# A change to a kernel

A Trainium2 kernel in Tile for eight cores. Each change is traced through the code before it is run; then its result is given, and at the end why.

## The inputs

From the reference program:

~~~python
D_MODEL = 1024
BATCH = 1
SEQ = 512
DEPTH = 2
GRID_W = 64
CTX_LEN = 256
N_MIXERS = 3
N_MOD = 9
D_FF = 2816
MACARON_W = 0.5
NORM_EPS = 1e-6
NEG_INF = -1e9
DA_HEADS = 8
DA_HEAD_DIM = 64
DA_Q_BLOCK = 128
ROPE_BASE = 10000.0
ROPE_PAIRS = DA_HEAD_DIM // 4
NA_HEADS = 16
NA_HEAD_DIM = D_MODEL // NA_HEADS
NA_ROWS = 8
NA_COLS = 16
RW_HEAD = 64
RW_HEADS = D_MODEL // RW_HEAD
RW_DECAY_LORA = 64
RW_AAA_LORA = 64
RW_GATE_LORA = 160
RW_LN_EPS = 64e-5
kernel_name = 'hybrid_diffattn_natten_rwkv7_dit'
_drawn_inputs = setup_float32
def setup_float32(seed: int = 0) -> dict:
    key = jax.random.key(0)
    ks = iter(jax.random.split(key, 48))
    f32 = jnp.float32
    D, F = D_MODEL, D_FF
    n_a, n_b, n_c = [len(range(m, DEPTH, N_MIXERS)) for m in range(N_MIXERS)]
    def nrm(shape, scale):
        return jax.random.normal(next(ks), shape, f32) * scale
    def gain(shape):
        return 1.0 + nrm(shape, 0.05)
    return {
        'x': nrm((BATCH, SEQ, D), 1.0),
        'c': nrm((BATCH, D), 1.0),
        'ctx': nrm((BATCH, CTX_LEN, D), 1.0),
        'c_ctx': nrm((D,), 1.0),
        'ada_w': nrm((DEPTH, D, N_MOD * D), 0.5 * D ** -0.5),
        'ada_b': nrm((DEPTH, N_MOD * D), 0.02),
        'norm_g': gain((DEPTH, 6, D)),
        'ffn_w_in': nrm((DEPTH, 2, D, 2 * F), D ** -0.5),
        'ffn_w_out': nrm((DEPTH, 2, F, D), F ** -0.5),
        'da_w_in': nrm((n_a, D, 3 * D), D ** -0.5),
        'da_w_out': nrm((n_a, D, D), D ** -0.5),
        'da_lambda': nrm((n_a, 4, DA_HEAD_DIM), 0.1),
        'da_subln_g': gain((n_a, 2 * DA_HEAD_DIM)),
        'na_w_in': nrm((n_b, D, 3 * D), D ** -0.5),
        'na_w_out': nrm((n_b, D, D), D ** -0.5),
        'na_rpb': nrm((n_b, NA_HEADS, 2 * NA_ROWS - 1, 2 * NA_COLS - 1), 0.2),
        'rw_mu': jax.random.uniform(next(ks), (n_c, 6, D), f32),
        'rw_w_in': nrm((n_c, D, 3 * D), D ** -0.5),
        'rw_w_out': nrm((n_c, D, D), D ** -0.5),
        'rw_w0': jax.random.uniform(next(ks), (n_c, 2, D), f32, -6.0, -1.0),
        'rw_w1': nrm((n_c, 2, D, RW_DECAY_LORA), D ** -0.5),
        'rw_w2': nrm((n_c, 2, RW_DECAY_LORA, D), 0.1 * RW_DECAY_LORA ** -0.5),
        'rw_a0': nrm((n_c, 2, D), 0.1),
        'rw_a1': nrm((n_c, 2, D, RW_AAA_LORA), D ** -0.5),
        'rw_a2': nrm((n_c, 2, RW_AAA_LORA, D), RW_AAA_LORA ** -0.5),
        'rw_g1': nrm((n_c, D, RW_GATE_LORA), D ** -0.5),
        'rw_g2': nrm((n_c, RW_GATE_LORA, D), RW_GATE_LORA ** -0.5),
        'rw_k_k': 0.85 + nrm((n_c, D), 0.05),
        'rw_k_a': gain((n_c, D)),
        'rw_r_k': nrm((n_c, RW_HEADS, RW_HEAD), 0.1),
        'rw_ln_g': gain((n_c, D)),
        'rw_ln_b': nrm((n_c, D), 0.02),
    }
def setup_float32(seed=0):
    import zlib
    import numpy as np
    out = dict(_drawn_inputs(seed))
    spreads = {}
    factors = {'da_subln_g': 3.453, 'na_rpb': 5.283}
    for name, (base, spread) in spreads.items():
        noise = np.random.default_rng([zlib.crc32(name.encode()), seed]).standard_normal(out[name].shape)
        drawn = base * np.exp(spread * noise) if base else spread * noise
        out[name] = __import__('jax').numpy.asarray(drawn.astype(out[name].dtype))
    for name, factor in factors.items():
        out[name] = (out[name] * factor).astype(out[name].dtype)
    return out
def setup_inputs():
    return {k: jnp.asarray(v).astype(jnp.bfloat16) for k, v in setup_float32(0).items()}
~~~

## The kernel

This version passes the check below. Parts that the changes do not touch are left out, as marked.

~~~python
import math
import numpy as np
import ml_dtypes
import concourse.bass as bass
from concourse import mybir
FP = mybir.dt.float32
BF = mybir.dt.bfloat16
ACT = mybir.ActivationFunctionType
ALU = mybir.AluOpType
AX = mybir.AxisListType
GROUPS = [list(range(8))]
EPS = 1e-6
FSH = 352
# ... lines 14 to 21 left out
def _rope_tables():
    t = np.arange(512)
    pos = np.stack([t // 64, t % 64], axis=0).astype(np.float32)
# ... lines 25 to 27 left out
    for p in range(128):
        axis, pair = (p % 64) // 32, p % 16
        ang = pos[axis] * freq[pair]
# ... lines 31 to 47 left out
                w[kc - c + 15, c, k] = 1.0
            else:
                w[31, c, k] = -1e9
    return w.reshape(32, 2048)
class Kern:
    def __init__(self, tc, ins, outs):
        self.tc, self.nc, self.ins, self.out = tc, tc.nc, ins, outs[0]
    def exchange(self, out, in_, stream, **pat):
        with self.tc.collective(replica_groups=GROUPS, shared_outs=[out], sems=1, stream=stream) as cc:
# ... lines 57 to 97 stand in the diff
        src = self.ins["ffn_w_in"][l, i].rearrange("(k p) f -> p k f", p=128)
# ... lines 99 to 123 stand in the diff
        n = 3 * nw
        ps = self.ps.tile([128, 16, 2], FP, name="adaps", tag="st")
        for i in range(n):
            for k in range(8):
                o = 128 * (i % 3)
# ... lines 129 to 134 stand in the diff
            out=M, in0=every[:].rearrange("p r n t -> p (r n) t"),
            in1=bias.unsqueeze(2).to_broadcast([128, 8 * n, 2]), op=ALU.add)
        return mi
    def derive(self, l, s, coef):
        nc, M, g = self.nc, self.M[l], self.gT
        A = self.cp.tile([128, 8, 2], FP, name=f"A{l}{s}")
        G = self.cp.tile([128, 8, 2], FP, name=f"G{l}{s}")
        m = lambda j: M[:, 8 * j : 8 * j + 8, :]
        gb = lambda j: g[:, 6 * l + j, :].unsqueeze(2).to_broadcast([128, 8, 2])
        nc.vector.scalar_tensor_tensor(out=A[:], in0=m(3 * s + 1), scalar=1.0, in1=gb(2 * s), op0=ALU.add, op1=ALU.mult)
        nc.vector.scalar_tensor_tensor(out=G[:], in0=m(3 * s + 2), scalar=coef, in1=gb(2 * s + 1), op0=ALU.mult, op1=ALU.mult)
        return A, m(3 * s), G
    def table(self, name, after):
        with self.tc.issue_after(after.ins), self.tc.high_priority():
            self.tab = self.nc.scalar.preload_act_table_set(name)
    def act(self, **k):
        i = self.nc.scalar.activation(**k)
        if self.tab is not None:
            self.tc.add_manual_dep(i.ins, self.tab.ins.name, mybir.DependencyInfo(mybir.DependencyClass.NoSync, mybir.DependencyReason.DATA), reason="table order")
        return i
    def rsqrt(self, out, ms, scale, tag):
        n = ms.shape[-1]
        l = self.sp.tile([128, n], FP, name="lnm", tag="lnm" + tag)
        self.act(out=l[:], in_=ms, func=ACT.Ln, scale=scale, bias=self.eps[:])
        return self.act(out=out, in_=l[:], func=ACT.Exp, scale=-0.5)
    def rstd(self, sq, n, tag):
        nc = self.nc
        ss = self.ps.tile([128, 512], FP, name="ss", tag="st")
        for k in range(8):
            nc.tensor.matmul(ss[:, 0:n], self.ones1024[:], sq[:, k, :], start=(k == 0), stop=(k == 7))
        r = self.sp.tile([128, n], BF, name="rstd", tag="rstd" + tag)
        self.last_exp = self.rsqrt(r[:], ss[:, 0:n], 1.0, tag)
        return r[:].unsqueeze(1).to_broadcast([128, 8, n])
    def bc(self, v, t, n):
        return v[:, :, t : t + 1].to_broadcast([128, 8, n])
    def pre(self, st, A):
        nc, h, n, t = self.nc, st["h"], st["n"], st["t"]
        nm = st["name"]
        with self.tc.high_priority():
            sq = self.sp.tile([128, 8, n], BF, name="sq", tag="sq" + nm)
            self.act(out=sq[:], in_=h[:], func=ACT.Square)
            ha = self.sp.tile([128, 8, n], BF, name="ha", tag="ha" + nm)
            nc.vector.tensor_tensor(out=ha[:], in0=h[:], in1=self.bc(A, t, n), op=ALU.mult)
            rb = self.rstd(sq, n, nm)
            nc.vector.tensor_tensor(out=ha[:], in0=ha[:], in1=rb, op=ALU.mult)
            u = self.sp.tile([128, 8, n], BF, name="u", tag="u" + nm, bufs=1)
            ui = nc.vector.tensor_tensor(out=u[:], in0=ha[:], in1=st["B"][st["s"]][:], op=ALU.add)
            ug = self.xp.tile([128, 8, 8, n], BF, name="ug", tag="ug" + nm)
            self.exchange(ug[:], u[:], nm, repeat="R p k f -> S p R k f")
        return ug, ui
    def post(self, st, y, G):
        nc, h, n, t = self.nc, st["h"], st["n"], st["t"]
        nm = st["name"]
        with self.tc.high_priority():
            sq = self.sp.tile([128, 8, n], BF, name="sq", tag="sq" + nm)
            self.act(out=sq[:], in_=y, func=ACT.Square)
            yg = self.sp.tile([128, 8, n], BF, name="yg", tag="ha" + nm)
            nc.vector.tensor_tensor(out=yg[:], in0=y, in1=self.bc(G, t, n), op=ALU.mult)
# ... lines 193 to 199 stand in the diff
        o, m = FCH[c]
# ... lines 201 to 235 stand in the diff
            n, t, nm = st["n"], st["t"], st["name"]
            bx = self.sp.tile([128, 8, n], BF, name="Bx", tag="Bx" + nm)
            self.nc.gpsimd.tensor_copy(bx[:], self.bc(self.mods[s][1], t, n))
            st["B"][s] = bx
    def silu_table(self):
# ... lines 241 to 287 stand in the diff
            self.nc.tensor.matmul(ps, w[:, k, s, :], ug[:, :, k, :], start=(k == 0), stop=(k == 7))
    def proj_V(self, V, slot, w, ug, n):
        nc = self.nc
        g = 128 // n
        nch = 8 // g
        ps = self.ps.tile([128, 4, 128], FP, name="vps", tag="y")
        for i in range(nch):
            for k in range(8):
                for q in range(g):
                    nc.tensor.matmul(ps[n * q : n * q + n, i, :], ug[:, g * i + q, k, :], w[:, k, 2, :], start=(k == 0), stop=(k == 7))
        nc.scalar.copy(out=V[:, slot : slot + nch, :], in_=ps[:, 0:nch, :])
    def window_V(self, V, slot, w, ug):
        nc = self.nc
        ps = self.ps.tile([128, 512], FP, name="vT", tag="y")
        self.proj_T(ps[:], w, 2, ug, 512)
        vw = self.ap.tile([128, 4, 8, 32], BF, name="vw", tag="vw")
        src = ps[:].rearrange("p (r c) -> p r c", r=8)
        for b in range(4):
            eng = nc.vector.tensor_copy if b % 2 else nc.scalar.copy
            eng(out=vw[:, b], in_=src[:, :, WIN0[b] : WIN0[b] + 32])
        pt = self.ps.tile([128, 8, 128], BF, name="vt", tag="st")
        flat = vw[:].rearrange("p b r c -> p (b r c)")
        for j in range(8):
            nc.tensor.transpose(pt[:, j, :], flat[:, 128 * j : 128 * j + 128], self.ident[:])
        nc.vector.tensor_copy(V[:, slot : slot + 8, :], pt[:])
    def out_proj(self, st, og, wo, y):
        nc, n = self.nc, st["n"]
        for r in range(8):
            for d in range(8):
# ... lines 317 to 329 stand in the diff
        self.act(out=raw[:], in_=ps, func=ACT.Copy, scale=scale)
        rot = self.ps.tile([128, 512], FP, name="rot", tag="y")
        nc.tensor.matmul(rot[:], self.perm[:], raw[:], start=True, stop=True)
        t1 = self.sp.tile([128, 512], BF, name="t1", tag="t1", bufs=1)
        nc.vector.tensor_tensor(out=t1[:], in0=raw[:], in1=self.cos[:], op=ALU.mult)
        t2 = self.sp.tile([128, 512], FP, name="t2", tag="t2", bufs=1)
        nc.vector.tensor_tensor(out=t2[:], in0=rot[:], in1=self.sin[:], op=ALU.mult)
# ... lines 337 to 371 stand in the diff
        ss = self.sp.tile([128, nt], FP, name="oss", tag="oss" + nm)
        for t in range(nt):
            sq = self.sp.tile([128, 128], BF, name="osq", tag="osq")
            self.act(out=sq[:], in_=O[:, 128 * t : 128 * t + 128], func=ACT.Square, accum_out=ss[:, t : t + 1])
        r = self.sp.tile([128, nt], FP, name="orstd", tag="orstd" + nm)
        self.last_exp = self.rsqrt(r[:], ss[:], 1.0 / 128, "o" + nm)
        ob = self.sp.tile([128, nt, 128], BF, name="obn", tag="obn" + nm, bufs=1)
# ... lines 379 to 401 stand in the diff
        kT = self.ap.tile([128, 768], BF, name="kT", tag="kT")
        qTc = self.ap.tile([128, 256], BF, name="qTc", tag="qTc")
        qTx = self.ap.tile([128, 512], BF, name="qTx", tag="qTx")
        V = self.ap.tile([128, 10, 128], BF, name="V", tag="V")
        ugc = sc["ug"]
        ps = self.ps.tile([128, 2, 512], FP, name="big", tag="big")
        self.proj_T(ps[:, 0, 0:256], w, 1, ugc, 256)
# ... lines 409 to 483 stand in the diff
        qT = self.ap.tile([128, 4, 8, 16], BF, name="qT", tag="qTx")
        V = self.ap.tile([128, 10, 128], BF, name="V", tag="V")
        ugc = sc["ug"]
# ... lines 487 to 493 stand in the diff
        self.proj_T(ps[:, 0, :], w, 1, ugx, 512)
        self.proj_T(ps[:, 1, :], w, 0, ugx, 512)
        nc.vector.tensor_copy(kT[:, 256:768], ps[:, 0, :])
# ... lines 497 to 516 stand in the diff
        rp = self.cp.tile([32, 32], BF, name="rp")
        nc.vector.memset(rp[:], 1.0)
        nc.sync.dma_start(out=rp[0:30, 0:31], in_=self.ins["na_rpb"][0].rearrange("h a b -> (h a) b")[bass.ds(pid * 30, 30), :])
        pt = self.ps.tile([32, 32], BF, name="rpt", tag="st")
        nc.tensor.transpose(pt[:], rp[:], self.ident[0:32, 0:32])
        rpT = self.cp.tile([32, 32], BF, name="rpT")
        nc.vector.tensor_copy(rpT[:], pt[:])
        oh = self.wp.tile([32, 2048], BF, name="oh", tag="ada", bufs=3)
        nc.sync.dma_start(out=oh[:], in_=nc.inline_tensor(_bf(_window_onehot()), name="window_onehot")[:])
        tt = self.wp.tile([32, 2048], BF, name="tt", tag="ada", bufs=3)
        for i in range(4):
            ps = self.ps.tile([128, 512], FP, name="ohp", tag="y")
            nc.tensor.matmul(ps[0:32, :], rpT[:], oh[:, 512 * i : 512 * i + 512], start=True, stop=True)
            nc.scalar.copy(out=tt[:, 512 * i : 512 * i + 512], in_=ps[0:32, :])
# ... lines 531 to 533 left out
        self.bias = self.cp.tile([128, 4, 2, 256], BF, name="bias")
        for r in range(8):
            for h in range(2):
                nc.sync.dma_start(
                    out=self.bias[16 * r : 16 * r + 16, :, h, :],
                    in_=T[h].rearrange("(b c) a k -> c b (a k)", b=4)[:, :, 32 * (7 - r) : 32 * (15 - r)])
    def da_consts(self):
        nc, ins, cp = self.nc, self.ins, self.cp
        self.perm = cp.tile([128, 128], BF, name="perm")
        nc.sync.dma_start(out=self.perm[:], in_=nc.inline_tensor(_bf(_perm()), name="rope_perm")[:])
        cos, sin = _rope_tables()
        self.cos = cp.tile([128, 512], BF, name="cos")
        nc.sync.dma_start(out=self.cos[:], in_=nc.inline_tensor(_bf(cos), name="rope_cos")[:])
        self.sin = cp.tile([128, 512], BF, name="sin")
        nc.sync.dma_start(out=self.sin[:], in_=nc.inline_tensor(_bf(sin), name="rope_sin")[:])
        lv = cp.tile([128, 4, 64], BF, name="lv")
        nc.sync.dma_start(out=lv[:], in_=ins["da_lambda"][0].partition_broadcast(128))
        sg = cp.tile([128, 1], BF, name="sg")
        nc.sync.dma_start(out=sg[:], in_=ins["da_subln_g"][0].rearrange("(p o) -> p o", o=1))
        self.subg = cp.tile([128, 1], FP, name="subg")
        nc.vector.tensor_scalar(out=self.subg[:], in0=sg[:], scalar1=1.0 - LAM_INIT, scalar2=None, op0=ALU.mult)
        lp = cp.tile([128, 2, 64], FP, name="lp")
        nc.vector.tensor_tensor(out=lp[:], in0=lv[:, 0:4:2, :], in1=lv[:, 1:4:2, :], op=ALU.mult)
        ls = cp.tile([128, 2], FP, name="ls")
        nc.vector.tensor_reduce(out=ls[:], in_=lp[:], axis=AX.X, op=ALU.add)
        le = cp.tile([128, 2], FP, name="le")
        self.act(out=le[:], in_=ls[:], func=ACT.Exp)
        self.lam = cp.tile([128, 1], FP, name="lam")
        nc.vector.scalar_tensor_tensor(out=self.lam[:], in0=le[:, 0:1], scalar=LAM_INIT, in1=le[:, 1:2], op0=ALU.add, op1=ALU.subtract)
    def run(self):
        tc, nc, ins = self.tc, self.nc, self.ins
        MS = bass.MemoryType
        import contextlib
        with contextlib.ExitStack() as es:
            pool = lambda name, bufs, **k: es.enter_context(tc.tile_pool(name=name, bufs=bufs, **k))
# ... lines 569 to 571 left out
            self.sp = pool("s", 2)
# ... lines 573 to 577 left out
    def body(self):
        tc, nc, ins, cp = self.tc, self.nc, self.ins, self.cp
        self.pid = pid = nc.partition_id()
        self.tab = nc.scalar.preload_act_table_set("natural_log_exp_and_others")
        crow = cp.tile([16, 128], BF, name="crow")
        nc.sync.dma_start(out=crow[0:8, :], in_=ins["c"][0].rearrange("(k p) -> k p", p=128))
        nc.sync.dma_start(out=crow[8:16, :], in_=ins["c_ctx"].rearrange("(k p) -> k p", p=128))
        self.ident = cp.tile([128, 128], BF, name="ident")
        nc.sync.dma_start(out=self.ident[:], in_=nc.inline_tensor(_bf(np.eye(128)), name="identity")[:])
        self.plan_loads()
        self.need(("ada", "p", 0))
        xr = self.xp.tile([64, 1024], BF, name="xr", tag="hgx")
        nc.scalar.dma_start(out=xr[:], in_=ins["x"][0])
        cr = self.xp.tile([32, 1024], BF, name="cr", tag="hgc")
        nc.scalar.dma_start(out=cr[:], in_=ins["ctx"][0])
        grow = cp.tile([96, 128], BF, name="grow")
        nc.scalar.dma_start(out=grow[:], in_=ins["norm_g"].rearrange("l j (k p) -> (l j k) p", p=128))
        brow = cp.tile([72, 2, 128], BF, name="brow")
        nc.scalar.dma_start(out=brow[:], in_=ins["ada_b"].rearrange("l (m p) -> m l p", p=128))
# ... lines 597 to 601 left out
        for nm, n in (("c", 32), ("x", 64)):
            self.hm[nm] = []
            for i in range(1):
                t = cp.tile([128, 8, 3, n], BF, name=f"hm{nm}{i}")
                nc.gpsimd.memset(t[:], 0.0)
                self.hm[nm].append(t)
        crs = cp.tile([16, 128], BF, name="crs")
        ce = cp.tile([16, 128], FP, name="ce")
        self.act(out=ce[:], in_=crow[:], func=ACT.Exp, scale=-1.0)
        nc.vector.tensor_scalar(out=ce[:], in0=ce[:], scalar1=1.0, scalar2=None, op0=ALU.add)
        nc.vector.reciprocal(out=ce[:], in_=ce[:])
        nc.vector.tensor_tensor(out=crs[:], in0=ce[:], in1=crow[:], op=ALU.mult)
        pt = self.ps.tile([128, 16], BF, name="cps", tag="st")
        nc.tensor.transpose(pt[:], crs[:], self.ident[0:16, 0:16])
        self.cT = cp.tile([128, 8, 2], BF, name="cT")
        nc.vector.tensor_copy(self.cT[:].rearrange("p k t -> p t k"), pt[:].rearrange("p (t k) -> p t k", t=2))
        self.gT = cp.tile([128, 12, 8], FP, name="gT")
        pt = self.ps.tile([128, 96], BF, name="gps", tag="st")
        nc.tensor.transpose(pt[:], grow[:], self.ident[0:96, 0:96])
        nc.vector.tensor_copy(self.gT[:].rearrange("p j k -> p (j k)"), pt[:])
        bT = cp.tile([128, 2, 72], FP, name="bT")
        for l in range(2):
            pt = self.ps.tile([128, 72], BF, name="bps", tag="st")
            nc.tensor.transpose(pt[:], brow[:, l, :], self.ident[0:72, 0:72])
# ... lines 626 to 632 stand in the diff
            n = st["n"]
            pt = self.ps.tile([128, 8, 64], BF, name="hps", tag="st")
            for k in range(8):
                nc.tensor.transpose(pt[:, k, 0:n], row[:, 128 * k : 128 * k + 128], self.ident[0:n, 0:n])
            st["h"] = self.sp.tile([128, 8, n], FP, name="h", tag="h" + st["name"], bufs=1)
            nc.vector.tensor_copy(st["h"][:], pt[:, :, 0:n])
# ... lines 639 to 661 stand in the diff
        for k in range(8):
            o = 64 * (k // 4)
            nc.tensor.transpose(pt[o : o + 64, k % 4, :], hb[:, k, :], self.ident[:])
        ob = self.sp.tile([128, 512], BF, name="ob", bufs=1)
        nc.vector.tensor_copy(ob[:], pt[:].rearrange("p k f -> p (k f)"))
        oe = self.xp.tile([128, 8, 512], BF, name="oe", tag="ugx")
        self.exchange(oe[:], ob[:], "x", repeat="R p f -> S p R f")
        dst = self.out[0].rearrange("(r t) (h f) -> h t r f", r=8, h=2)
        for h, eng in ((0, nc.sync), (1, nc.scalar)):
            eng.dma_start(out=dst[h], in_=oe[64 * h : 64 * h + 64, :, :])
def kernel(tc, ins, outs):
    Kern(tc, ins, outs).run()
~~~

## The check

Each version is built for the chip and then run in the instruction-level simulator with its race detector on. The run must end, and the outputs must be finite and agree with the reference within bounds. A version can fail by a data race, a semaphore race, a deadlock, NaN or inf, wrong values, a read of memory that it has not written, or a refusal by the build. The simulator fills memory that was never written with NaN and refuses most reads of bytes that still belong to an earlier tile. Tile gives a tile its slot at its first write; tiles of one tag take their slots in the order in which the code first writes them, while other ready work may be reordered; a deadlock over slots is found when the kernel is built.

## Change 1, to the kernel above

~~~diff
--- before.py
+++ after.py
@@ -57,41 +57,58 @@
             inc = cc.remote_dma_broadcast_einops(out, in_, remote_sem=cc.sems[0], **pat)
             cc.wait_inc(cc.sems[0], inc, acquire=[out])
     def plan_loads(self):
-        self.todo, self.have, self.gate = [], {}, None
-        for l in range(2):
-            name = ("da", "na")[l]
-            if l == 0:
-                self.plan_ada("p", 0, 0, 384)
-            self.plan_win(l, 0)
-            self.plan_wout(l, 0)
-            if l == 0:
-                self.plan_ada("q", 0, 3072, 768)
-            self.plan_attn(name, l)
-            self.plan_win(l, 1)
-            if l == 0:
-                self.plan_ada("r", 1, 0, 1152)
-            self.plan_wout(l, 1)
+        self.todo, self.have, self.gate, self.slots, self.tag_of = [], {}, None, {}, {}
+        self.plan_ada("p", 0, 0, 384)
+        self.plan_win(0, 0)
+        self.plan_wout(0, 0)
+        self.plan_ada("q", 0, 3072, 768)
+        self.plan_qkv("da", 0)
+        self.plan_win(0, 1)
+        self.plan_wo("da", 0)
+        self.plan_wout(0, 1)
+        self.plan_ada("r", 1, 0, 1152)
+        self.plan_win(1, 0)
+        self.plan_wout(1, 0)
+        self.plan_qkv("na", 1)
+        self.plan_wo("na", 1)
+        self.plan_win(1, 1)
+        self.plan_wout(1, 1)
     def plan(self, key, shape, tag, bufs, pieces):
+        self.slots.setdefault(tag, bufs)
         def first():
+            self.slots[tag] -= 1
+            self.tag_of[key] = tag
             self.have[key] = self.wp.tile(shape, BF, name=tag, tag=tag, bufs=bufs)
-        for i, (kb, f) in enumerate(pieces):
-            self.todo.append((key, kb, first if i == 0 else None, f))
-    def pop(self):
-        key, kb, first, f = self.todo.pop(0)
+        for i, f in enumerate(pieces):
+            self.todo.append((key, tag, first if i == 0 else None, f))
+    def pop(self, i=0):
+        key, tag, first, f = self.todo.pop(i)
         if first:
             first()
-        o, i = f(self.have[key])
-        d = self.nc.sync.dma_start(out=o, in_=i)
+        o, src = f(self.have[key])
+        d = self.nc.sync.dma_start(out=o, in_=src)
         if self.gate is not None:
-            self.tc.add_manual_dep(d.ins, self.gate.ins.name, mybir.DependencyInfo(mybir.DependencyClass.Sync, mybir.DependencyReason.DATA), reason="weight load behind an exchange")
-        return kb
-    def burst(self, inst, kb):
+            self.tc.add_manual_dep(d.ins, self.gate.ins.name, mybir.DependencyInfo(mybir.DependencyClass.Sync, mybir.DependencyReason.DATA), reason="paced weight load")
+    def tick(self, inst, n=1):
         self.gate = inst
-        while kb > 0 and self.todo:
-            kb -= self.pop()
+        for _ in range(n):
+            seen = set()
+            for i, (key, tag, first, f) in enumerate(self.todo):
+                if key not in seen and (first is None or (self.slots[tag] > 0 and tag not in seen)):
+                    self.pop(i)
+                    break
+                seen |= {key, tag}
+            else:
+                return
+    def done(self, *keys):
+        for k in keys:
+            self.slots[self.tag_of[k]] += 1
     def need(self, *keys):
-        while any(t[0] in keys for t in self.todo):
-            self.pop()
+        while True:
+            i = next((i for i, t in enumerate(self.todo) if t[0] in keys), None)
+            if i is None:
+                break
+            self.pop(i)
         r = [self.have[k] for k in keys]
         return r if len(r) > 1 else r[0]
     def plan_win(self, l, i):
@@ -99,25 +116,26 @@
         pc = []
         for k in range(0, 8, 4):
             for s in range(2):
-                pc.append((352, lambda t, s=s, k=k: (t[:, k : k + 4, s, :], src[:, k : k + 4, bass.ds(self.pid * FSH + s * 2816, FSH)])))
+                pc.append(lambda t, s=s, k=k: (t[:, k : k + 4, s, :], src[:, k : k + 4, bass.ds(self.pid * FSH + s * 2816, FSH)]))
         self.plan(("win", l, i), [128, 8, 2, FSH], "win", 2, pc)
     def plan_wout(self, l, i):
         src = self.ins["ffn_w_out"][l, i].rearrange("(r j) d -> j r d", j=FSH)
         for c, (o, n) in enumerate(FCH):
             self.plan(("wout", l, i, c), [128, 8, 1024], "wout", 5, [
-                (n * 4, lambda t, h=h, o=o, n=n: (t[0:n, 2 * h : 2 * h + 2, :], src[o : o + n, 2 * h : 2 * h + 2, :])) for h in range(4)])
-    def plan_attn(self, name, l):
+                lambda t, h=h, o=o, n=n: (t[0:n, 2 * h : 2 * h + 2, :], src[o : o + n, 2 * h : 2 * h + 2, :]) for h in range(4)])
+    def plan_qkv(self, name, l):
         src = self.ins[name + "_w_in"][0].rearrange("(k p) f -> p k f", p=128)
         self.plan(("wqkv", l), [128, 8, 3, 128], "wqkv", 1, [
-            (512, lambda t, s=s: (t[:, :, s, :], src[:, :, bass.ds(self.pid * 128 + s * 1024, 128)])) for s in range(3)])
+            lambda t, s=s: (t[:, :, s, :], src[:, :, bass.ds(self.pid * 128 + s * 1024, 128)]) for s in range(3)])
+    def plan_wo(self, name, l):
         srco = self.ins[name + "_w_out"][0].rearrange("(r p) d -> p r d", p=128)
         self.plan(("wo", l), [128, 8, 1024], "wout", 5, [
-            (512, lambda t, h=h: (t[:, 2 * h : 2 * h + 2, :], srco[:, 2 * h : 2 * h + 2, :])) for h in range(4)])
+            lambda t, h=h: (t[:, 2 * h : 2 * h + 2, :], srco[:, 2 * h : 2 * h + 2, :]) for h in range(4)])
     def plan_ada(self, tag, l, off, per):
         src = self.ins["ada_w"][l].rearrange("(k p) f -> p k f", p=128)
         for j in range(0, per, 384):
             self.plan(("ada", tag, j // 384), [128, 8, 384], "ada", 3, [
-                (384, lambda t, j=j, k=k: (t[:, k : k + 4, :], src[:, k : k + 4, bass.ds(self.pid * per + off + j, 384)])) for k in (0, 4)])
+                lambda t, j=j, k=k: (t[:, k : k + 4, :], src[:, k : k + 4, bass.ds(self.pid * per + off + j, 384)]) for k in (0, 4)])
     def ada_mm(self, nw, tag, bias, M):
         nc = self.nc
         ws = [self.need(("ada", tag, j)) for j in range(nw)]
@@ -129,6 +147,7 @@
                 nc.tensor.matmul(ps[:, i, :], ws[i // 3][:, k, o : o + 128], self.cT[:, k, :], start=(k == 0), stop=(k == 7))
         mine = self.cp.tile([128, n, 2], FP, name="adam" + tag)
         mi = nc.vector.tensor_copy(mine[:], ps[:, 0:n, :])
+        self.done(*[("ada", tag, j) for j in range(nw)])
         every = self.cp.tile([128, 8, n, 2], FP, name="adae" + tag)
         self.exchange(every[:], mine[:], "m", repeat="R p n t -> S p R n t")
         nc.vector.tensor_tensor(
@@ -193,7 +212,7 @@
             rb = self.rstd(sq, n, nm)
             nc.vector.tensor_tensor(out=yg[:], in0=yg[:], in1=rb, op=ALU.mult)
             nc.vector.tensor_tensor(out=h[:], in0=h[:], in1=yg[:], op=ALU.add)
-    def ffn_in(self, st, ug, w, c):
+    def ffn_in(self, st, ug, w, c, half=None):
         nc, n, nm = self.nc, st["n"], st["name"]
         N = 8 * n
         hm = self.hm[nm][0]
@@ -201,35 +220,41 @@
         ps = self.ps.tile([128, 2, 512], FP, name="big", tag="big")
         for s in range(2):
             for k in range(8):
-                nc.tensor.matmul(ps[0:m, s, 0:N], w[:, k, s, o : o + m], ug[:, :, k, :], start=(k == 0), stop=(k == 7))
+                mm = nc.tensor.matmul(ps[0:m, s, 0:N], w[:, k, s, o : o + m], ug[:, :, k, :], start=(k == 0), stop=(k == 7))
+            if half and s == 0:
+                half()
+            if s or nm == "x":
+                self.tick(mm)
         sa = self.sp.tile([128, N], BF, name="sa", tag="sa" + nm)
         self.last_silu = self.act(out=sa[0:m, :], in_=ps[0:m, 0, 0:N], func=ACT.Silu)
-        hi = nc.vector.tensor_tensor(
+        nc.vector.tensor_tensor(
             out=hm[0:m, :, c, :], in0=ps[0:m, 1, 0:N].rearrange("p (r f) -> p r f", r=8),
             in1=sa[0:m, :].rearrange("p (r f) -> p r f", r=8), op=ALU.mult)
         if c < 2:
             return None
         hg = self.xp.tile([128, 8, 3, n], BF, name="hg", tag="hg" + nm)
         self.exchange(hg[:], hm[:], nm, rearrange="R p S c f -> S p R c f")
-        return hg, hi
+        return hg
     def ffn_out(self, st, hg, w, y, lo, hi):
         nc, n = self.nc, st["n"]
         for j in range(lo, hi):
             c, r = divmod(j, 8)
             m = FCH[c][1]
             for d in range(8):
-                nc.tensor.matmul(y[:, d, 0:n], w[c][0:m, r, 128 * d : 128 * d + 128], hg[0:m, r, c, :],
+                mm = nc.tensor.matmul(y[:, d, 0:n], w[c][0:m, r, 128 * d : 128 * d + 128], hg[0:m, r, c, :],
                                  start=(j == 0 and d == 0), stop=(j == 23 and d == 7))
+            if j % 8 == 3:
+                self.tick(mm)
     def new_y(self):
         return self.ps.tile([128, 8, 64], FP, name="y", tag="y")
-    def start(self, st, s, kb=None):
+    def start(self, st, s, ticks=0):
         if st["s"] == s:
             return
         st["s"] = s
         A, B, _ = self.mods[s]
         st["ug"], ui = self.pre(st, A)
-        if kb is not None:
-            self.burst(ui, kb)
+        if ticks:
+            self.tick(ui, ticks)
     def prep(self, s, sts):
         self.mods[s] = self.derive(s[0], s[1], 1.0 if s[1] == 1 else 0.5)
         for st in sts:
@@ -241,47 +266,42 @@
         self.table("silu_and_others", self.last_exp)
     def exp_table(self):
         self.table("natural_log_exp_and_others", self.last_silu)
-    def ffn(self, sc, sx, s, nxt, kbs, c_started=False, mid=None, late=None):
+    def ffn(self, sc, sx, s, nxt, ticks=1, hgc=None, x_first=False, mid=None, late=None):
         l, i = s[0], s[1] // 2
         w_in = self.need(("win", l, i))
-        hgc = None
-        if not c_started:
-            if sc is None:
-                self.start(sx, s, kbs[0])
-                self.silu_table()
-            else:
-                for c in range(3):
-                    if c == 1:
-                        self.start(sx, s, kbs[0])
-                        self.silu_table()
-                    hgc = self.ffn_in(sc, sc["ug"], w_in, c)
-        else:
-            hgc = c_started
-            self.start(sx, s, kbs[0])
+        def start_x():
+            self.start(sx, s, ticks)
             self.silu_table()
-        if hgc:
-            self.burst(hgc[1], kbs[1])
+        if sc is None or hgc or x_first:
+            start_x()
+        if sc is not None and not hgc:
+            for c in range(3):
+                hgc = self.ffn_in(sc, sc["ug"], w_in, c, start_x if c == 0 and not x_first else None)
         for c in range(3):
             hgx = self.ffn_in(sx, sx["ug"], w_in, c)
-        self.burst(hgx[1], kbs[2])
+        self.done(("win", l, i))
         self.exp_table()
         if mid:
             mid()
-        w_out = self.need(*[("wout", l, i, c) for c in range(3)])
+        wk = [("wout", l, i, c) for c in range(3)]
+        w_out = self.need(*wk)
         G = self.mods[s][2]
         if sc is not None:
             y = self.new_y()
-            self.ffn_out(sc, hgc[0], w_out, y, 0, 24)
+            self.ffn_out(sc, hgc, w_out, y, 0, 24)
         yx = self.new_y()
-        self.ffn_out(sx, hgx[0], w_out, yx, 0, 7)
+        self.ffn_out(sx, hgx, w_out, yx, 0, 8)
+        self.done(wk[0])
         if sc is not None:
             self.post(sc, y[:, :, 0 : sc["n"]], G)
         if late:
             late()
-        self.ffn_out(sx, hgx[0], w_out, yx, 7, 16)
+        self.ffn_out(sx, hgx, w_out, yx, 8, 16)
+        self.done(wk[1])
         if sc is not None:
             self.start(sc, nxt)
-        self.ffn_out(sx, hgx[0], w_out, yx, 16, 24)
+        self.ffn_out(sx, hgx, w_out, yx, 16, 24)
+        self.done(wk[2])
         self.post(sx, yx[:], G)
     def proj_T(self, ps, w, s, ug, N):
         for k in range(8):
@@ -317,13 +337,6 @@
                 nc.tensor.matmul(y[:, d, 0:n], wo[:, r, 128 * d : 128 * d + 128], og[:, r, :],
                                  start=(r == 0 and d == 0), stop=(r == 7 and d == 7))
         return y[:, :, 0:n]
-    def transpose_P(self, p, nch):
-        nc = self.nc
-        pt = self.ps.tile([128, 6, 128], BF, name="pt", tag="st")
-        for c in range(nch):
-            nc.tensor.transpose(pt[:, c, :], p[:, 128 * c : 128 * c + 128], self.ident[:])
-        pts = self.sp.tile([128, 6, 128], BF, name="pts", tag="pts")
-        return pt, pts
     def rope(self, ps, scale, dst):
         nc = self.nc
         raw = self.sp.tile([128, 512], BF, name="raw", tag="raw", bufs=1)
@@ -337,35 +350,47 @@
         nc.vector.tensor_tensor(out=dst, in0=t1[:], in1=t2[:], op=ALU.add)
     def da_scores(self, qT, qo, kT, nk):
         nc = self.nc
-        ps_, sums = [], []
+        ps_ = []
+        sm = self.sp.tile([128, 2], FP, name="sm", tag="sm")
+        nm = self.sp.tile([128, 2], FP, name="nmax", tag="nmax")
         for j in range(2):
             S = self.ps.tile([128, 1024], FP, name="big", tag="big")
             lo = slice(64 * j, 64 * j + 64)
             for a in range(0, nk, 512):
                 b = min(a + 512, nk)
-                nc.tensor.matmul(S[:, a:b], qT[lo, qo : qo + 128], kT[lo, a:b], start=True, stop=True)
-            nm = self.sp.tile([128, 1], FP, name="nmax", tag="nmax")
-            nc.vector.tensor_reduce(out=nm[:], in_=S[:, 0:nk], axis=AX.X, op=ALU.max, negate=True)
-            p = self.sp.tile([128, 768], BF, name="p", tag="p")
-            sm = self.sp.tile([128, 1], FP, name="sm", tag="sm")
-            self.act(out=p[:, 0:nk], in_=S[:, 0:nk], func=ACT.Exp, bias=nm[:], scale=1.0, accum_out=sm[:])
+                mm = nc.tensor.matmul(S[:, a:b], qT[lo, qo : qo + 128], kT[lo, a:b], start=True, stop=True)
+            nc.vector.tensor_reduce(out=nm[:, j : j + 1], in_=S[:, 0:nk], axis=AX.X, op=ALU.max, negate=True)
+            p = self.sp.tile([128, 768], BF, name="p", tag="p%d" % j)
+            self.act(out=p[:, 0:nk], in_=S[:, 0:nk], func=ACT.Exp, bias=nm[:, j : j + 1], scale=1.0, accum_out=sm[:, j : j + 1])
             ps_.append(p)
-            sums.append(sm)
-        c0 = self.sp.tile([128, 1], FP, name="c0", tag="c0")
-        c1 = self.sp.tile([128, 1], FP, name="c1", tag="c1")
-        nc.vector.reciprocal(out=c0[:], in_=sums[0][:])
-        nc.vector.reciprocal(out=c1[:], in_=sums[1][:])
-        nc.vector.tensor_tensor(out=c1[:], in0=c1[:], in1=self.lam[:], op=ALU.mult)
-        nc.vector.tensor_scalar(out=ps_[1][:, 0:nk], in0=ps_[1][:, 0:nk], scalar1=c1[:], scalar2=None, op0=ALU.mult)
+        self.tick(mm)
+        c = self.sp.tile([128, 2], FP, name="cs", tag="cs")
+        nc.vector.reciprocal(out=c[:], in_=sm[:])
+        nc.vector.tensor_scalar(out=ps_[1][:, 0:nk], in0=ps_[1][:, 0:nk], scalar1=c[:, 1:2], scalar2=self.lam[:], op0=ALU.mult, op1=ALU.mult)
         pc = self.sp.tile([128, 768], BF, name="pc", tag="pc")
-        nc.vector.scalar_tensor_tensor(out=pc[:, 0:nk], in0=ps_[0][:, 0:nk], scalar=c0[:], in1=ps_[1][:, 0:nk], op0=ALU.mult, op1=ALU.subtract)
+        nc.vector.scalar_tensor_tensor(out=pc[:, 0:nk], in0=ps_[0][:, 0:nk], scalar=c[:, 0:1], in1=ps_[1][:, 0:nk], op0=ALU.mult, op1=ALU.subtract)
         return pc
-    def da_values(self, pc, V, nch, O, oo):
-        nc = self.nc
-        pt, pts = self.transpose_P(pc, nch)
+    def turn(self, pc, nch, eng=None):
+        nc = self.nc
+        pt = self.ps.tile([128, 8, 128], BF, name="pt", tag="st")
+        for c in range(nch):
+            nc.tensor.transpose(pt[:, c, :], pc[:, 128 * c : 128 * c + 128], self.ident[:])
+        pts = self.sp.tile([128, 8, 128], BF, name="pts", tag="pts")
         nc.scalar.copy(out=pts[:, 0:nch, :], in_=pt[:, 0:nch, :])
+        return pts
+    def da_values(self, pts, V, nch, O, oo):
+        nc = self.nc
         for c in range(nch):
             nc.tensor.matmul(O[:, oo : oo + 128], pts[:, c, :], V[:, c, :], start=(c == 0), stop=(c == nch - 1))
+    def pipeline(self, scores, n, nch, values, hooks={}):
+        pcs = [scores(0), scores(1)] if n > 1 else [scores(0)]
+        for t in range(n):
+            pts = self.turn(pcs[t], nch)
+            if t + 2 < n:
+                pcs.append(scores(t + 2))
+            if t in hooks:
+                hooks[t]()
+            values(t, pts)
     def da_norm(self, st, O):
         nc, n, nm = self.nc, st["n"], st["name"]
         nt = 8 * n // 128
@@ -379,23 +404,21 @@
         for t in range(nt):
             nc.vector.tensor_scalar(out=ob[:, t, :], in0=O[:, 128 * t : 128 * t + 128], scalar1=r[:, t : t + 1], scalar2=None, op0=ALU.mult)
         return ob
-    def da_send(self, st, ob, kb):
+    def da_send(self, st, ob):
         nc, n, nm = self.nc, st["n"], st["name"]
         nt = 8 * n // 128
         pt = self.ps.tile([128, 4, 128], BF, name="opt", tag="st")
         for t in range(nt):
             nc.tensor.transpose(pt[:, t, :], ob[:, t, :], self.ident[:])
         om = self.sp.tile([128, 8, n], BF, name="om", tag="om" + nm, bufs=1)
-        omi = nc.vector.tensor_scalar(out=om[:].rearrange("p r f -> p (r f)"), in0=pt[:, 0:nt, :].rearrange("p t q -> p (t q)"), scalar1=self.subg[:], scalar2=None, op0=ALU.mult)
-        og = self.gather_o(st, om)
-        self.burst(omi, kb)
-        return og
+        nc.vector.tensor_scalar(out=om[:].rearrange("p r f -> p (r f)"), in0=pt[:, 0:nt, :].rearrange("p t q -> p (t q)"), scalar1=self.subg[:], scalar2=None, op0=ALU.mult)
+        return self.gather_o(st, om)
     def gather_o(self, st, om):
         n, nm = st["n"], st["name"]
         og = self.xp.tile([128, 8, n], BF, name="og", tag="og" + nm)
         self.exchange(og[:], om[:], nm, rearrange="R p S f -> S p R f")
         return og
-    def diff_attention(self, sc, sx, s, nxt, kbs):
+    def diff_attention(self, sc, sx, s, nxt):
         nc = self.nc
         G = self.mods[s][2]
         w = self.need(("wqkv", 0))
@@ -409,75 +432,71 @@
         self.proj_T(ps[:, 1, 0:256], w, 0, ugc, 256)
         nc.vector.tensor_copy(kT[:, 0:256], ps[:, 0, 0:256])
         self.act(out=qTc[:], in_=ps[:, 1, 0:256], func=ACT.Copy, scale=0.125)
-        self.start(sx, s, kbs[0])
+        self.start(sx, s, 2)
         self.proj_V(V, 0, w, ugc, 32)
         Oc = self.ps.tile([128, 512], FP, name="O", tag="y")
-        pcs = [self.da_scores(qTc, 128 * t, kT, 256) for t in range(2)]
-        for t in range(2):
-            self.da_values(pcs[t], V, 2, Oc, 128 * t)
+        self.pipeline(lambda t: self.da_scores(qTc, 128 * t, kT, 256), 2, 2, lambda t, p: self.da_values(p, V, 2, Oc, 128 * t))
         obc = self.da_norm(sc, Oc)
         ugx = sx["ug"]
         ps = self.ps.tile([128, 2, 512], FP, name="big", tag="big")
         self.proj_T(ps[:, 0, :], w, 1, ugx, 512)
         self.proj_T(ps[:, 1, :], w, 0, ugx, 512)
-        ogc = self.da_send(sc, obc, kbs[1])
+        ogc = self.da_send(sc, obc)
         self.rope(ps[:, 0, :], 1.0, kT[:, 256:768])
         self.rope(ps[:, 1, :], 0.125, qTx[:])
         self.proj_V(V, 2, w, ugx, 64)
+        self.done(("wqkv", 0))
         wo = self.need(("wo", 0))
         Ox = self.ps.tile([128, 512], FP, name="O", tag="y")
-        pcs = []
-        for t in range(4):
-            pcs.append(self.da_scores(qTx, 128 * t, kT, 768))
-            if t:
-                self.da_values(pcs[t - 1], V, 6, Ox, 128 * (t - 1))
-            if t == 0:
-                yc = self.out_proj(sc, ogc, wo, self.new_y())
-            if t == 1:
-                self.post(sc, yc, G)
-            if t == 2:
-                self.start(sc, nxt)
-        self.da_values(pcs[3], V, 6, Ox, 384)
+        def c_out():
+            self.post(sc, self.out_proj(sc, ogc, wo, self.new_y()), G)
+        self.pipeline(lambda t: self.da_scores(qTx, 128 * t, kT, 768), 4, 6, lambda t, p: self.da_values(p, V, 6, Ox, 128 * t),
+                      {0: c_out, 2: lambda: self.start(sc, nxt)})
         w_in = self.need(("win", 0, 1))
         obx = self.da_norm(sx, Ox)
         self.silu_table()
         self.ffn_in(sc, sc["ug"], w_in, 0)
-        ogx = self.da_send(sx, obx, kbs[2])
+        ogx = self.da_send(sx, obx)
         for c in (1, 2):
             hgc = self.ffn_in(sc, sc["ug"], w_in, c)
         self.exp_table()
         yx = self.out_proj(sx, ogx, wo, self.new_y())
+        self.done(("wo", 0))
         self.post(sx, yx, G)
         return hgc
-    def na_scores(self, b, h, qT, kT):
+    def na_scores(self, b, qT, kT):
         nc = self.nc
         w0 = WIN0[b]
-        lo = slice(64 * h, 64 * h + 64)
         kx = kT[:, 256:768].rearrange("p (r c) -> p r c", r=8)
-        S = self.ps.tile([128, 512], FP, name="big", tag="big")
-        q = qT[lo, b, :, :].rearrange("p r c -> p (r c)")
-        nc.tensor.matmul(S[:, 256:512], self.ident[:], self.bias[:, b, h, :], start=True, stop=False)
-        nc.tensor.matmul(S[:, 0:256], q, kT[lo, 0:256], start=False, stop=False)
-        nc.tensor.matmul(S[:, 256:512], q, kx[lo, :, w0 : w0 + 32], start=False, stop=True)
-        nm = self.sp.tile([128, 1], FP, name="nmax", tag="nmax")
-        nc.vector.tensor_reduce(out=nm[:], in_=S[:], axis=AX.X, op=ALU.max, negate=True)
-        p = self.sp.tile([128, 512], BF, name="p", tag="p")
-        sm = self.sp.tile([128, 1], FP, name="sm", tag="sm")
-        self.act(out=p[:], in_=S[:], func=ACT.Exp, bias=nm[:], scale=1.0, accum_out=sm[:])
-        c0 = self.sp.tile([128, 1], FP, name="c0", tag="c0")
-        nc.vector.reciprocal(out=c0[:], in_=sm[:])
-        pc = self.sp.tile([128, 512], BF, name="pc", tag="pc")
-        nc.vector.tensor_scalar(out=pc[:], in0=p[:], scalar1=c0[:], scalar2=None, op0=ALU.mult)
-        return pc
-    def na_values(self, b, h, pc, V, O):
-        nc = self.nc
-        lo = slice(64 * h, 64 * h + 64)
-        pt, pts = self.transpose_P(pc, 4)
-        (nc.scalar.copy if h else nc.vector.tensor_copy)(out=pts[:, 0:4, :], in_=pt[:, 0:4, :])
+        S = self.ps.tile([128, 2, 512], FP, name="big", tag="big")
+        for h in range(2):
+            nc.tensor.matmul(S[:, h, 256:512], self.ident[:], self.bias[:, b, h, :], start=True, stop=False)
+        for h in range(2):
+            lo = slice(64 * h, 64 * h + 64)
+            q = qT[lo, b, :, :].rearrange("p r c -> p (r c)")
+            nc.tensor.matmul(S[:, h, 0:256], q, kT[lo, 0:256], start=False, stop=False)
+            mm = nc.tensor.matmul(S[:, h, 256:512], q, kx[lo, :, w0 : w0 + 32], start=False, stop=True)
+        self.tick(mm)
+        nm = self.sp.tile([128, 2], FP, name="nmax", tag="nmax")
+        sm = self.sp.tile([128, 2], FP, name="sm", tag="sm")
+        p = self.sp.tile([128, 2, 512], BF, name="pn", tag="pn", bufs=1)
+        for h in range(2):
+            nc.vector.tensor_reduce(out=nm[:, h : h + 1], in_=S[:, h, :], axis=AX.X, op=ALU.max, negate=True)
+            self.act(out=p[:, h, :], in_=S[:, h, :], func=ACT.Exp, bias=nm[:, h : h + 1], scale=1.0, accum_out=sm[:, h : h + 1])
+        c = self.sp.tile([128, 2], FP, name="cs", tag="cs")
+        nc.vector.reciprocal(out=c[:], in_=sm[:])
+        pc = self.sp.tile([128, 2, 512], BF, name="pcn", tag="pcn")
+        for h in range(2):
+            nc.vector.tensor_scalar(out=pc[:, h, :], in0=p[:, h, :], scalar1=c[:, h : h + 1], scalar2=None, op0=ALU.mult)
+        return pc[:].rearrange("p h k -> p (h k)")
+    def na_values(self, b, pts, V, O):
+        nc = self.nc
         for c in range(4):
             slot = c if c < 2 else 2 * b + c
-            nc.tensor.matmul(O[lo, 128 * b : 128 * b + 128], V[:, slot, 64 * h : 64 * h + 64], pts[:, c, :], start=(c == 0), stop=(c == 3))
-    def na_attention(self, sc, sx, s, nxt, kbs):
+            for h in range(2):
+                lo = slice(64 * h, 64 * h + 64)
+                nc.tensor.matmul(O[lo, 128 * b : 128 * b + 128], V[:, slot, 64 * h : 64 * h + 64], pts[:, 4 * h + c, :], start=(c == 0), stop=(c == 3))
+    def na_attention(self, sc, sx, s, nxt):
         nc = self.nc
         w = self.need(("wqkv", 1))
         kT = self.ap.tile([128, 768], BF, name="kT", tag="kT")
@@ -487,7 +506,7 @@
         ps = self.ps.tile([128, 2, 512], FP, name="big", tag="big")
         self.proj_T(ps[:, 0, 0:256], w, 1, ugc, 256)
         nc.vector.tensor_copy(kT[:, 0:256], ps[:, 0, 0:256])
-        self.start(sx, s, kbs[0])
+        self.start(sx, s, 2)
         self.proj_V(V, 0, w, ugc, 32)
         ugx = sx["ug"]
         ps = self.ps.tile([128, 2, 512], FP, name="big", tag="big")
@@ -497,20 +516,14 @@
         self.act(out=qT[:], in_=ps[:, 1, :].rearrange("p (r b c) -> p b r c", r=8, b=4), func=ACT.Copy, scale=0.125)
         self.window_V(V, 2, w, ugx)
         O = self.ps.tile([128, 512], FP, name="O", tag="y")
-        prev = None
-        for b in range(4):
-            for h in range(2):
-                pc = self.na_scores(b, h, qT, kT)
-                if prev:
-                    self.na_values(*prev, V, O)
-                prev = (b, h, pc)
-        self.na_values(*prev, V, O)
+        self.done(("wqkv", 1))
+        self.pipeline(lambda b: self.na_scores(b, qT, kT), 4, 8, lambda b, p: self.na_values(b, p, V, O))
         wo = self.need(("wo", 1))
         om = self.sp.tile([128, 8, 64], BF, name="om", tag="omx", bufs=1)
-        omi = nc.vector.tensor_copy(om[:].rearrange("p r (b c) -> p b r c", b=4), O[:].rearrange("p (b r c) -> p b r c", b=4, r=8))
+        nc.vector.tensor_copy(om[:].rearrange("p r (b c) -> p b r c", b=4), O[:].rearrange("p (b r c) -> p b r c", b=4, r=8))
         og = self.gather_o(sx, om)
-        self.burst(omi, kbs[1])
         y = self.out_proj(sx, og, wo, self.new_y())
+        self.done(("wo", 1))
         self.post(sx, y, self.mods[s][2])
     def na_bias(self):
         nc, pid = self.nc, self.pid
@@ -626,7 +639,7 @@
             nc.vector.tensor_copy(bT[:, l, :], pt[:])
         self.M = [cp.tile([128, 72, 2], FP, name=f"M{l}") for l in range(2)]
         mi = self.ada_mm(1, "p", bT[:, 0, 0:24], self.M[0][:, 0:24, :])
-        self.burst(mi, 1408)
+        self.tick(mi, 4)
         sc = {"name": "c", "n": 32, "t": 1, "s": None, "B": {}}
         sx = {"name": "x", "n": 64, "t": 0, "s": None, "B": {}}
         for st, row in ((sc, cr), (sx, xr)):
@@ -639,23 +652,23 @@
         self.mods = {}
         self.prep((0, 0), [sc, sx])
         self.start(sc, (0, 0))
-        self.da_consts()
         def ada_q():
             self.ada_mm(2, "q", bT[:, 0, 24:72], self.M[0][:, 24:72, :])
             self.prep((0, 1), [sc, sx])
         def ada_r():
             self.ada_mm(3, "r", bT[:, 1, :], self.M[1][:])
             self.prep((1, 0), [sc, sx])
-        self.ffn(sc, sx, (0, 0), (0, 1), (6200, 2048, 3072), late=ada_q)
+        self.ffn(sc, sx, (0, 0), (0, 1), ticks=8, x_first=True, late=ada_q)
         self.prep((0, 2), [sc, sx])
-        hgc = self.diff_attention(sc, sx, (0, 1), (0, 2), (1536, 4096, 1024))
-        self.ffn(sc, sx, (0, 2), (1, 0), (1536, 4096, 2560), c_started=hgc, mid=ada_r)
+        self.da_consts()
+        hgc = self.diff_attention(sc, sx, (0, 1), (0, 2))
+        self.ffn(sc, sx, (0, 2), (1, 0), hgc=hgc, mid=ada_r)
         self.prep((1, 1), [sc, sx])
         self.na_bias()
-        self.ffn(sc, sx, (1, 0), (1, 1), (1536, 4096, 2560))
+        self.ffn(sc, sx, (1, 0), (1, 1))
         self.prep((1, 2), [sx])
-        self.na_attention(sc, sx, (1, 1), (1, 2), (4096, 2048))
-        self.ffn(None, sx, (1, 2), None, (2048, 4096, 2560))
+        self.na_attention(sc, sx, (1, 1), (1, 2))
+        self.ffn(None, sx, (1, 2), None)
         hb = self.sp.tile([128, 8, 64], BF, name="hb", bufs=1)
         nc.vector.tensor_copy(hb[:], sx["h"][:])
         pt = self.ps.tile([128, 4, 128], BF, name="ops", tag="st")
~~~

### Trace

1. The diff, hunk by hunk.
 - `plan_loads` to `need`: the kB budgets go. `slots` and `tag_of` count free slots per weight tag; `tick` loads only where a slot is free.
 - `plan_*`: pieces lose their sizes, and `plan_attn` is split in two.
 - `ada_mm`: `done` on tag `ada`.
 - `ffn_in`, `ffn_out`, `start`, `ffn`: ticks, a `half` hook, split points 8 and 16.
 - `da_scores`, `turn`, `pipeline`: tag `p` becomes `p0` and `p1`, `sm`/`nmax`/`cs` are [128,2], `pts` grows to 8 chunks.
 - `na_scores`, `na_values`: both heads in one `big` tile, new tags `pn` (bufs=1) and `pcn`.
 - `body`: `da_consts` moves behind `prep((0, 2), ...)`, with new call arguments.

2. Can `tick` write tiles of one tag out of order? The test is `first is None or (self.slots[tag] > 0 and tag not in seen)`. A blocked first piece puts its key and its tag in `seen`, so later tiles of that tag stay back. The `wout` order planned is wout00 (3), wo0, wout01 (3), wout10 (3), wo1, wout11 (3). `need` asks in that same order.

3. Does `done` come too early? `wk[0]` is released after j = 0..7 of x, when c has already run all 24. j = 8..15 reads `w[1]`, and j = 16..23 reads `w[2]`. `("win", l, i)` is released after the three x chunks. `("wqkv", 0)` goes after the second `proj_V`, `("wo", 0)` after x's `out_proj`. Each release follows the last reader in code order.

4. Can `need` force a load without a free slot? wout has 5 slots: wout00 takes 3, wo0 the 4th, wout01 c0 the 5th, and the rest follow the three releases. By `need(("wo", 0))` all of wout00 is released. For `ada`, p uses 1 and q 2, both released before r's 3; `oh` and `tt` come after r. The gate is always an earlier instruction, so no cycle arises here.

5. Is `da_consts` late for a reader? `perm`, `cos`, `sin`, `lam` and `subg` are first read in `diff_attention`, called just after. Its `Exp` follows `exp_table()` from the first `ffn` and is tied to `self.tab`. Written before read.

6. The `half` hook runs `start_x` after the s=0 matmuls. It takes a `st` tile, not `big`. It sets `last_exp`, then loads the silu table, and the `Silu` of that chunk is issued by `act` after it. With `x_first`, x starts before the c loop. With `hgc`, or with `sc is None`, the first branch starts x. Each path defines what follows.

7. PSUM in `na_scores`: head h owns bank h of `S`. The bias matmul with `start=True` clears that bank, columns 0:256 then find clear bits and overwrite, and columns 256:512 add. In `na_values` the heads interleave on partitions 0–63 and 64–127. The Trainium skill (PSUM) puts the zero region at bank × quadrants written, so the two groups do not clear each other.

8. Pipeline slots: `pcs` holds two tiles. `turn(pcs[t])` emits its transposes before `scores(t + 2)`, so the two `pcn` or `pc` slots rotate: trip 0 reads slot 0 and scores(2) takes it, trip 1 frees slot 1 for scores(3), trips 2 and 3 add none. `pt` is 8·128·2 = 2048 B, exactly one bank. In na, `pts[:, 4 * h + c, :]` reaches 7 of 8.

9. Operands: `scalar1=c[:, 1:2], scalar2=self.lam[:]` are both fp32 [128,1] scalars. c1·lam on p1, less from c0·p0, is the former arithmetic. The two columns of `sm` are filled before `reciprocal`.

10. SBUF space. Growth in `sp`, two bufs: `p` 3072 B becomes `p0`+`p1` 6144 (+3072). `pts` goes 3072 → 4096 (+1024). `pn` is 2048, `pcn` 4096. That is +10240 B per partition; the scalar tags change by bytes. Does the rest leave room?

11. Sum of printed tiles, bytes per partition.
 - Weights: win 11264·2 = 22528, wout 16384·5 = 81920, wqkv 6144, ada 6144·3 = 18432; 129024.
 - `xp`, at least one buf per tag: ugx 8192, ugc 4096, hgx 3072, hgc 1536, ogx 1024, ogc 512; 18432.
 - `cp`: bias 4096, hm 4608, cos and sin 2048, M 1152, adae 1152, A and G 768, lv and lp 1024, perm, ident and the `ones1024` of assumed 256 each, the rows, gT, bT and small ones; about 18700.
 - `sp`: sq and ha 6144, u 1536, rstd and lnm 1152, sa 3072, Bx 3072, h 3072, raw/t1/t2 4096, p0/p1 6144, pc 3072, pts 4096, pn 2048, pcn 4096, osq 512, obn 1536, om 1536, hb and ob 2048; 47232 and some 200 small.
 - `ap`, one buf: kT 1536, qTc 512, qTx 1024, V 2560, vw 2048; 7680.
 Total about 221270.

12. The limit: the Trainium skill (SBUF) gives 224 KiB active and about 208 KiB usable after the descriptor scratch, 212992 B. The sum exceeds it by about 8.3 kB. The version before sums to about 211030, which fits with under 2 kB to spare, so the count agrees with a passing kernel and with single-buffered `xp` and `ap`. The pool lines 569–571 and 573–577 are left out; more buffers would only raise the sum. What remains open is whether the scratch is really reserved in this build: at 229376 B the new total would fit.

13. Weighing. Slot order, table order, PSUM bits and operands close on printed lines. The one fault found is space: with the scratch reserved, `pn`, `pcn`, `p1` and the larger `pts` push the pools past the partition, met at build before any run. The `bufs=1` on `pn` shows tightness but saves only 2048 B. The forecast is a refusal for space, with real doubt over the reserve.

Verdict before the run: the build refuses it (chance of passing: 42 in 100).

### Result

The version was refused by the build.

~~~text
ValueError: Not enough space for pool "s" with 46.6875 kb per partition, max_allocated=0 in MemoryType.SB. There was 44.875 kb per partition left
Pool allocated at kernel.py:680
~~~

## Trying a fix

Steps 10 to 12 found this: the 46.6875 kb asked for pool "s" hold the 10240 B of growth, over 44.875 kb left by at least 1856 B. Pools after "s" likely need more, so tag sharing and single-buffered `p0`, `p1` return all 10240 B.

~~~diff
--- before.py
+++ after.py
@@ -361,5 +361,5 @@
                 mm = nc.tensor.matmul(S[:, a:b], qT[lo, qo : qo + 128], kT[lo, a:b], start=True, stop=True)
             nc.vector.tensor_reduce(out=nm[:, j : j + 1], in_=S[:, 0:nk], axis=AX.X, op=ALU.max, negate=True)
-            p = self.sp.tile([128, 768], BF, name="p", tag="p%d" % j)
+            p = self.sp.tile([128, 768], BF, name="p", tag="p%d" % j, bufs=1)
             self.act(out=p[:, 0:nk], in_=S[:, 0:nk], func=ACT.Exp, bias=nm[:, j : j + 1], scale=1.0, accum_out=sm[:, j : j + 1])
             ps_.append(p)
@@ -480,5 +480,5 @@
         nm = self.sp.tile([128, 2], FP, name="nmax", tag="nmax")
         sm = self.sp.tile([128, 2], FP, name="sm", tag="sm")
-        p = self.sp.tile([128, 2, 512], BF, name="pn", tag="pn", bufs=1)
+        p = self.sp.tile([128, 2, 512], BF, name="pn", tag="t2", bufs=1)
         for h in range(2):
             nc.vector.tensor_reduce(out=nm[:, h : h + 1], in_=S[:, h, :], axis=AX.X, op=ALU.max, negate=True)
@@ -486,5 +486,5 @@
         c = self.sp.tile([128, 2], FP, name="cs", tag="cs")
         nc.vector.reciprocal(out=c[:], in_=sm[:])
-        pc = self.sp.tile([128, 2, 512], BF, name="pcn", tag="pcn")
+        pc = self.sp.tile([128, 2, 512], BF, name="pcn", tag="pc")
         for h in range(2):
             nc.vector.tensor_scalar(out=pc[:, h, :], in0=p[:, h, :], scalar1=c[:, h : h + 1], scalar2=None, op0=ALU.mult)
@@ -670,5 +670,5 @@
         self.na_attention(sc, sx, (1, 1), (1, 2))
         self.ffn(None, sx, (1, 2), None)
-        hb = self.sp.tile([128, 8, 64], BF, name="hb", bufs=1)
+        hb = self.sp.tile([128, 8, 64], BF, name="hb", tag="raw", bufs=1)
         nc.vector.tensor_copy(hb[:], sx["h"][:])
         pt = self.ps.tile([128, 4, 128], BF, name="ops", tag="st")
@@ -676,5 +676,5 @@
             o = 64 * (k // 4)
             nc.tensor.transpose(pt[o : o + 64, k % 4, :], hb[:, k, :], self.ident[:])
-        ob = self.sp.tile([128, 512], BF, name="ob", bufs=1)
+        ob = self.sp.tile([128, 512], BF, name="ob", tag="t1", bufs=1)
         nc.vector.tensor_copy(ob[:], pt[:].rearrange("p k f -> p (k f)"))
         oe = self.xp.tile([128, 8, 512], BF, name="oe", tag="ugx")
~~~

Savings are 3072 B for `p0` and `p1`, 2048 for `pn` in `t2`, 3072 for `pcn` with `pc`, and 2048 for `hb` and `ob`. Pool "s" falls to 36.6875 kb, about its size before the change. Every earlier tile of a shared slot has its last reader earlier in code, so no slot cycle is expected. The remaining risk is a hidden fault in weight pacing or table order. Chance of passing: 82 in 100.

The patched version passed the check.

The run confirms that the smaller pool fits and that no second fault shows; the patched version was not run on a chip. The patch cures the fault by lowering the demand, and keeps the paced loads and the pipeline. It gives up the double buffering of `p0` and `p1`. That pools after "s" need room is a guess at left-out lines: no run tested the `pcn` hunk alone, which saves 3072 B, more than the 1856 B missing.

## Why change 1 failed

For tiles placed by tag alone, without `offset=`, a pool's demand is the sum over its tags of the largest tile, with padding, times `bufs`, since tiles of one tag share slots sized to the largest and different tags share no bytes, as the build's allocator counts it. Before the change "s" took 37632 B: one tag `p` served both attentions, and no `pn` or `pcn` existed.

On a chip. The build refuses this version, so no program exists and nothing reaches a chip.

The trace in hindsight. Steps 10 and 11 decided it: the growth and the itemised `sp` tiles, whose 47232 B recount exactly. Two figures in step 11 are false. "hgc 1536" overlooks `cr`, a [32, 1024] BF tile of 2048 B on the same tag, so `xp` comes to 18944 B at one buf per tag. The other is "some 200 small": the small `oss`, `orstd`, `lnm` and `sm`/`nmax`/`cs` tags take 576 B at 32-byte padding, and 47232 + 576 = 47808 is the pool's demand in bytes. Replacing `c0` and `c1` by `cs` gives back 64 B, so the net growth is 10176 B, and the patched version's 37568 B lies 64 B below the pool of the kernel that passed.

The "about 8.3 kB" excess is a whole-partition estimate. It rests on left-out pool lines and an assumed size for `ones1024`; the message confirms only 1856 B for "s" at its allocation. Step 12's doubt, whether the scratch is reserved, is settled in effect: the space did not suffice. No second fault was named, and the run showed none.

To carry over. When a change splits a pool tag, adds tags or enlarges a tile, add up that pool tag by tag, largest tile times bufs with padding, against what is left. Tiles that are never live together can share a tag.
